# A change to a kernel

A Trainium2 kernel in Tile for eight cores. Each change is traced through the code before it is run; then its result is given, and at the end why.

## The inputs

From the reference program:

~~~python
D_MODEL = 1024
BATCH = 1
SEQ = 512
DEPTH = 2
GRID_W = 64
CTX_LEN = 256
N_MIXERS = 2
N_HEADS = 16
HEAD_DIM = D_MODEL // N_HEADS
NA_KH = 8
NA_KW = 16
SWA_KV_HEADS = 4
SWA_GROUP = N_HEADS // SWA_KV_HEADS
SWA_WINDOW = 128
SWA_BLOCK = 128
D_FF = 4 * D_MODEL
ROPE_BASE = 10000.0
NORM_EPS = 1e-6
NEG_INF = -1e30
N_NA_LAYERS = (DEPTH + 1) // 2
N_SWA_LAYERS = DEPTH // 2
kernel_name = "hybrid_natten_swa_prefix_dit"
_drawn_inputs = setup_float32
def setup_float32(seed: int = 0) -> dict:
    key = jax.random.key(0)
    ks = jax.random.split(key, 24)
    f = jnp.float32
    d = D_MODEL
    kv_w = SWA_KV_HEADS * HEAD_DIM
    def nrm(k, shape, scale):
        return jax.random.normal(k, shape, f) * scale
    return {
        "x": nrm(ks[0], (BATCH, SEQ, d), 1.0),
        "c": nrm(ks[1], (BATCH, d), 1.0),
        "ctx": nrm(ks[2], (BATCH, CTX_LEN, d), 1.0),
        "c_ctx": nrm(ks[3], (d,), 1.0),
        "ada_w": nrm(ks[4], (DEPTH, d, 6 * d), 0.5 * d ** -0.5),
        "ada_b": nrm(ks[5], (DEPTH, 6 * d), 0.02),
        "g_mix": 1.0 + nrm(ks[6], (DEPTH, d), 0.02),
        "g_mlp": 1.0 + nrm(ks[7], (DEPTH, d), 0.02),
        "mlp_w1": nrm(ks[8], (DEPTH, d, D_FF), d ** -0.5),
        "mlp_w2": nrm(ks[9], (DEPTH, D_FF, d), D_FF ** -0.5),
        "na_wqkv": nrm(ks[10], (N_NA_LAYERS, d, 3 * d), d ** -0.5),
        "na_q_gain": 1.0 + nrm(ks[11], (N_NA_LAYERS, HEAD_DIM), 0.02),
        "na_k_gain": 1.0 + nrm(ks[12], (N_NA_LAYERS, HEAD_DIM), 0.02),
        "na_rpb": nrm(ks[13], (N_NA_LAYERS, N_HEADS, 2 * NA_KH - 1, 2 * NA_KW - 1), 0.1),
        "na_wo": nrm(ks[14], (N_NA_LAYERS, d, d), d ** -0.5),
        "swa_wqkv": nrm(ks[15], (N_SWA_LAYERS, d, d + 2 * kv_w), d ** -0.5),
        "swa_q_gain": 1.0 + nrm(ks[16], (N_SWA_LAYERS, HEAD_DIM), 0.02),
        "swa_k_gain": 1.0 + nrm(ks[17], (N_SWA_LAYERS, HEAD_DIM), 0.02),
        "swa_sink": nrm(ks[18], (N_SWA_LAYERS, N_HEADS), 0.5),
        "swa_wo": nrm(ks[19], (N_SWA_LAYERS, d, d), d ** -0.5),
    }
def setup_float32(seed=0):
    import zlib
    import numpy as np
    out = dict(_drawn_inputs(seed))
    spreads = {}
    factors = {'g_mix': 8.0,
     'g_mlp': 4.422,
     'na_q_gain': 8.0,
     'na_k_gain': 8.0,
     'na_rpb': 8.0,
     'swa_q_gain': 8.0,
     'swa_k_gain': 8.0,
     'swa_sink': 8.0}
    for name, (base, spread) in spreads.items():
        noise = np.random.default_rng([zlib.crc32(name.encode()), seed]).standard_normal(out[name].shape)
        drawn = base * np.exp(spread * noise) if base else spread * noise
        out[name] = __import__('jax').numpy.asarray(drawn.astype(out[name].dtype))
    for name, factor in factors.items():
        out[name] = (out[name] * factor).astype(out[name].dtype)
    return out
def setup_inputs():
    return {k: jnp.asarray(v).astype(jnp.bfloat16) for k, v in setup_float32(0).items()}
~~~

## The kernel

This version passes the check below. Parts that the changes do not touch are left out, as marked.

~~~python
import numpy as np
import ml_dtypes
from concourse import mybir
import concourse.bass as bass
BF = mybir.dt.bfloat16
F32 = mybir.dt.float32
FR = mybir.dt.float32r
I32 = mybir.dt.int32
AF = mybir.ActivationFunctionType
ALU = mybir.AluOpType
AX = mybir.AxisListType
G8 = [list(range(8))]
ALL = ("core_a", "core_b", "hbm")
EPS = 1e-6
NEG = -1e30
MAGIC = 1597463007
def input_shard_spec():
    return {
        "c": (None, ALL),
        "c_ctx": (ALL,),
        "ada_w": (None, ALL, None),
        "na_rpb": (None, ALL, None, None),
        "na_wo": (None, None, ALL),
        "swa_wo": (None, None, ALL),
        "swa_sink": (None, ALL),
        "mlp_w1": (None, None, ALL),
        "mlp_w2": (None, ALL, None),
    }
def _consts():
# ... lines 30 to 32 left out
    p = np.arange(128)[::-1]
    ci = (p // 8)[:, None, None]
    m = np.zeros((128, 3, 32, 8), np.float32)
    for t, (c0, k0) in enumerate(((0, 0), (16, 8), (48, 32))):
        c = c0 + ci
        cs = np.clip(c - 8, 0, 48)
        kk = k0 + kc
# ... lines 40 to 56 left out
def kernel(tc, ins, outs):
    nc = tc.nc
    V, S, P, T = nc.vector, nc.scalar, nc.gpsimd, nc.tensor
# ... lines 60 to 65 left out
    with ExitStack() as es:
        ET = mybir.EngineType
        es.enter_context(tc.manual_schedule(engines={ET.PE, ET.Activation, ET.DVE}))
        pool = es.enter_context(tc.sbuf_pool(name="sb", bufs=1))
        work = es.enter_context(tc.sbuf_pool(name="wk", bufs=2))
        psp = es.enter_context(tc.psum_pool(name="ps", bufs=4))
        pss = es.enter_context(tc.psum_pool(name="pS", bufs=2))
        cnt = [0]
        def sb(shape, dt, name=None):
            cnt[0] += 1
            return pool.tile(shape, dt, name=name or f"t{cnt[0]}")
        def wk(shape, dt, tag, bufs=2):
            cnt[0] += 1
            return work.tile(shape, dt, name=f"w{cnt[0]}", tag=tag, bufs=bufs)
        def tg(shape, dt, tag):
            cnt[0] += 1
            return pool.tile(shape, dt, name=f"g{cnt[0]}", tag=tag)
        def ps(shape, dt=F32):
            cnt[0] += 1
            return psp.tile(shape, dt, name=f"p{cnt[0]}", tag="ps")
        def psS(dt=F32):
            cnt[0] += 1
            return pss.tile([128, 1024], dt, name=f"s{cnt[0]}", tag="S")
        narrow = [False]
        def aux():
            return ps([128, 512]) if narrow[0] else psS()
        def after(inst, dep):
            tc.add_manual_dep(inst.ins, dep.ins.name, mybir.DependencyInfo(
                mybir.DependencyClass.Sync, mybir.DependencyReason.DATA), reason="load order")
        def bcast(dst, src, pat, stream, kind="repeat"):
            with tc.collective(replica_groups=G8, shared_outs=[dst], sems=1, stream=stream) as cc:
                (recv,) = cc.sems
                inc = cc.remote_dma_broadcast_einops(dst, src, remote_sem=recv, **{kind: pat})
                return cc.wait_inc(recv, inc, acquire=[dst])
        AGP = "R p f -> S p R f"
# ... lines 101 to 103 left out
        big = sb([128, 512 + 768], BF, "big")
        idb, rev = big[:, 0:128], big[:, 128:256]
        mlo, mup = big[:, 256:384], big[:, 384:512]
        vc = sb([2, 128], BF, "vc")
# ... lines 108 to 125 left out
        def wq_load(m):
            return nc.sync.dma_start(out=wq0[:, :, m * 128:m * 128 + 128],
                                     in_=ins["na_wqkv"][0].rearrange("(k p) f -> p k f", p=128)[:, :, bass.ds(pid * 128 + m * 1024, 128)])
# ... lines 129 to 134 left out
        idr = sb([128, 128], FR, "idr")
        V.tensor_copy(idr[:], idb)
        epst = sb([128, 1], F32, "epst")
        V.memset(epst[:], EPS)
        vps = ps([128, 2], BF)
        T.transpose(vps[:], vc[:], idb[0:2, 0:2])
        sil = sb([128, 2], F32, "sil")
        S.activation(sil[:], vps[:], AF.Silu)
# ... lines 143 to 145 left out
        V.tensor_tensor(s4[:, 2:4], sil[:], s4[:, 0:2], ALU.subtract)
        pm = ps([128, 16, 4])
        for i in range(16):
            T.matmul(pm[:, i, :], adaw0[:, i * 128:i * 128 + 128], s4[:], start=True, stop=True)
# ... lines 150 to 159 left out
        X = sb([128, 2, 272], BF, "X")
# ... lines 161 to 166 left out
        nc.sync.dma_start(out=sinkr[:], in_=ins["swa_sink"][:, :])
        gb = sb([128, 2, 64], BF, "gb")
        nc.sync.dma_start(out=gb[:, 0, :], in_=ins["swa_q_gain"][0, :].partition_broadcast(128))
        nc.sync.dma_start(out=gb[:, 1, :], in_=ins["swa_k_gain"][0, :].partition_broadcast(128))
        rope = sb([128, 2, 4, 64], F32, "rope")
        nc.sync.dma_start(out=rope[:].rearrange("p a b c -> p (a b c)"), in_=rope_d[:, :])
        chain = [p0g, p0g]
        def chained(inst, depth=2):
            after(inst, chain[-depth])
            chain.append(inst)
        chained(nc.sync.dma_start(out=adaw0[:, 2048:4096], in_=ins["ada_w"][0, :, 2048:4096]))
        chained(nc.sync.dma_start(out=adaw0[:, 4096:6144], in_=ins["ada_w"][0, :, 4096:6144]))
        wo, w1, w2 = {}, {}, {}
        def load_layer(i):
            depth = 2 - i
            wo[i] = sb([128, 8, 128], BF)
            w1[i] = sb([128, 8, 512], BF) if i == 0 else tg([128, 8, 512], BF, "whi0")
            w2[i] = sb([128, 4, 1024], BF) if i == 0 else tg([128, 4, 1024], BF, "whi1")
            chained(nc.sync.dma_start(out=wo[i][:], in_=ins["na_wo" if i == 0 else "swa_wo"][0].rearrange("(k p) f -> p k f", p=128)), depth)
            w1v = ins["mlp_w1"][i].rearrange("(k p) f -> p k f", p=128)
            w2v = ins["mlp_w2"][i].rearrange("(k p) f -> p k f", p=128)
            for q in range(2):
                chained(nc.sync.dma_start(out=w1[i][:, q * 4:q * 4 + 4, :], in_=w1v[:, q * 4:q * 4 + 4, :]), depth)
            for q in range(2):
                chained(nc.sync.dma_start(out=w2[i][:, q * 2:q * 2 + 2, :], in_=w2v[:, q * 2:q * 2 + 2, :]), depth)
        load_layer(0)
        uG = {"C": tg([128, 8, 256], BF, "ugC"), "L": tg([128, 8, 512], BF, "ugL")}
        ms0 = {"C": sb([128, 2], F32), "L": sb([128, 4], F32)}
        def x_in(c, key, t0, g, ev):
            pt = psS(BF)
            for e in range(2):
                for j in range(2):
                    T.transpose(pt[:, e * 256 + j * 128:e * 256 + j * 128 + 128], xt[c][:, j, (g * 2 + e) * 128:(g * 2 + e) * 128 + 128], idb)
            dst = uG[key][:, g * 2:g * 2 + 2, t0 * 128:t0 * 128 + 256]
            src = pt[:, 0:512].rearrange("p (e t) -> p e t", e=2)
            if ev is V:
                V.tensor_copy(dst, src)
            else:
                S.copy(dst, src)
        def x_sq(c, key, t0):
            for j in range(2):
                sq = wk([128, 1024], BF, "sq", 1)
                S.activation(sq[:], xt[c][:, j, :], AF.Square, accum_out=ms0[key][:, t0 + j:t0 + j + 1])
        SQ = {}
        def ssq_send(c):
            pq = ps([128, 2])
            for j in range(2):
                T.matmul(pq[:, j:j + 1], SQ[c][:, j * 128:j * 128 + 128], onesc[:], start=True, stop=True)
            def post():
                own_ = sb([128, 2], F32)
                V.tensor_copy(own_[:], pq[:])
                allq = sb([128, 8, 2], F32)
                bcast(allq[:], own_[:], AGP, "q" + c)
                QQ[c] = allq
            return post
        def stats_a(ms, nt, v):
            epsms = sb([128, nt], F32)
            V.tensor_scalar(epsms[:], ms[:], EPS / 1024, EPS * EPS, ALU.mult, ALU.add)
            ln = sb([128, nt], F32)
            S.activation(ln[:], ms[:], AF.Ln, bias=epst[:], scale=1.0 / 1024)
            st2 = sb([128, nt, 2], BF)
            P.memset(st2[:], 0.0)
            S.activation(st2[:, :, v], ln[:], AF.Exp, scale=0.5)
            rstd = sb([128, nt], F32)
            S.activation(rstd[:], ln[:], AF.Exp, scale=-0.5)
            r2 = sb([128, nt], FR)
            S.activation(r2[:], ln[:], AF.Exp, scale=-1.0)
            return dict(nt=nt, rstd=rstd, r2=r2, epsms=epsms, st2=st2)
        def stats_b(st):
            nt = st["nt"]
            pr = aux()
            for j in range(nt):
                T.matmul(pr[0:2, j * 128:j * 128 + 128], st["st2"][:, j, :], idb, start=True, stop=True)
            rows = sb([2, nt * 128], BF)
            st["rows"] = rows
            return lambda: S.copy(rows[:], pr[0:2, 0:nt * 128])
        def st_a(c):
            ms = sb([128, 2], F32)
            V.tensor_reduce(ms[:], QQ[c][:].rearrange("p r j -> p j r"), AX.X, ALU.add)
            ST[c] = stats_a(ms, 2, VV[c])
        def st_b(c):
            return stats_b(ST[c])
        QQ, ST = {}, {}
        VV = {"C": 1, "A": 0, "B": 0}
        sx = {}
        for g in range(4):
            x_in("C", "C", 0, g, V)
        x_sq("C", "C", 0)
        vps = psS(BF)
        T.transpose(vps[:, 0:24], vecA[:], idb[0:24, 0:24])
        vA = sb([128, 24], F32, "vA")
        V.tensor_copy(vA[:], vps[:, 0:24])
        mod0 = sb([128, 2, 8, 2], F32, "mod0")
        V.tensor_reduce(mod0[:].rearrange("p j s v -> p (j s v)"), part0G[:].rearrange("p r f -> p f r"), AX.X, ALU.add)
        V.tensor_tensor(mod0[:], mod0[:], vA[:, 0:16].rearrange("p (j s) -> p j s", j=2).unsqueeze(3).to_broadcast([128, 2, 8, 2]), ALU.add)
        a0 = sb([128, 8, 2], F32, "a0")
        V.scalar_tensor_tensor(a0[:], mod0[:, 1], 1.0, vA[:, 16:24].unsqueeze(2).to_broadcast([128, 8, 2]), ALU.add, ALU.mult)
        sh0 = sb([128, 8, 2], BF, "sh0")
        V.tensor_copy(sh0[:], mod0[:, 0])
        def brow(shG, w, width):
            pb = aux()
            for k in range(8):
                T.matmul(pb[0:2, 0:width], shG[:, k, :], w[:, k, :], start=(k == 0), stop=(k == 7))
            r = sb([2, width], BF)
            return r, lambda: S.copy(r[:], pb[0:2, 0:width])
        def do(f):
            p = f()
            if p:
                p()
        whi, wlo = {}, {}
        def fold(v):
            whi[v] = tg([128, 8, 384], BF, f"whi{v}")
            wlo[v] = tg([128, 8, 256], BF, f"wlo{v}")
            for k in range(8):
                if v == 1 and k % 2 == 0:
                    S.activation(whi[v][:, k, :], wq0[:, k, :], AF.Copy, scale=a0[:, k, v:v + 1])
                else:
                    V.tensor_scalar(whi[v][:, k, :], wq0[:, k, :], a0[:, k, v:v + 1], None, ALU.mult)
        def fold_lo(v):
            for k in range(8):
                V.scalar_tensor_tensor(wlo[v][:, k, :], wq0[:, k, 0:256], a0[:, k, v:v + 1], whi[v][:, k, 0:256], ALU.mult, ALU.subtract)
        fold(1)
        fold_lo(1)
        fold(0)
        own = {}
        def own_mods(layer, adaw, js, stream):
            nm = len(js)
            pmS = aux()
            pm = pmS[:, 0:32 * nm].rearrange("p (s m v) -> p s m v", s=8, m=nm)
            for s in range(8):
# ... lines 297 to 304 left out
        def own_mods2(layer, rec, js):
            vT = vBT[:]
            nm = len(js)
            md = sb([128, nm, 2], F32)
            V.tensor_reduce(md[:].rearrange("p m v -> p (m v)"), rec[:].rearrange("p r f -> p f r"), AX.X, ALU.add)
            V.tensor_tensor(md[:], md[:], vT[:, layer * 6 + js[0]:layer * 6 + js[-1] + 1].unsqueeze(2).to_broadcast([128, nm, 2]), ALU.add)
            for mi, j in enumerate(js):
                own[layer, j] = md[:, mi, :]
        def amul(layer, j, grow):
            a = sb([128, 2], F32)
            V.tensor_scalar(a[:], own[layer, j], 1.0, vBT[:, grow - 24:grow - 23], ALU.add, ALU.mult)
            return a
        def gather_sh(lst, stream):
            n = len(lst)
            s_ = sb([128, n, 2], F32)
            for i, (l, j) in enumerate(lst):
                V.tensor_copy(s_[:, i, :], own[l, j])
            g = sb([128, 8, n * 2], F32)
            bcast(g[:], s_[:].rearrange("p n v -> p (n v)"), AGP, stream)
            return g
        def gather_sh2(g, n):
            res = []
            for i in range(n):
                b = sb([128, 8, 2], BF)
                V.tensor_copy(b[:], g[:, :, i * 2:i * 2 + 2])
                res.append(b)
            return res
        gqk = sb([128, 1], F32, "gqk")
        vBT = sb([128, 18], F32, "vBT")
        def vec_t():
            vps = psS(BF)
            T.transpose(vps[:, 0:18], vec[:], idb[0:18, 0:18])
            V.tensor_copy(vBT[:], vps[:, 0:18])
            V.scalar_tensor_tensor(gqk[:], vBT[:, 16:17], 0.125, vBT[:, 17:18], ALU.mult, ALU.mult)
        def warm(n):
            w = aux()
            for _ in range(n):
                T.matmul(w[:, 0:256], idb, big[:, 0:256], start=True, stop=True)
        QB = {}
        qT = {"C": sb([128, 256], FR, "qTC"), "L": tg([128, 512], FR, "qTL")}
# ... lines 345 to 348 left out
        def qkv0_hi(c, v, tiles, zs, ks):
            for k in ks:
                for z, j in zip(zs, tiles):
                    T.matmul(z[:], uG[c][:, k, j * 128:j * 128 + 128], whi[v][:, k, :], start=(k == 0), stop=False)
        def qkv0_lo(c, v, tiles, zs, ks):
            for k in ks:
                for z, j in zip(zs, tiles):
                    T.matmul(z[:, 0:256], uG[c][:, k, j * 128:j * 128 + 128], wlo[v][:, k, :], start=False, stop=False)
        def qkv0_b(c, zs, tiles):
            st = sx[c]
            for i, j in enumerate(tiles):
                T.matmul(zs[i][:], st["rows"][:, j * 128:j * 128 + 128], b0[:], start=False, stop=True)
        def qkv0_fin(c, zs, tiles, late=False):
            st = sx[c]
            nt = len(tiles)
            ss = wk([128, nt, 4], F32, f"ss{nt}")
            ln = wk([128, nt, 4], F32, f"ln{nt}")
            rq = wk([128, nt * 4], F32, f"rq{nt}")
            for i, j in enumerate(tiles):
                sq = wk([128, 256], F32, "qsq")
                S.activation(sq[:], zs[i][:, 0:256], AF.Square)
                V.tensor_reduce(ss[:, i, :], sq[:].rearrange("p (h d) -> p h d", h=4), AX.X, ALU.add)
            for i, j in enumerate(tiles):
                S.activation(ln[:, i, :], ss[:, i, :], AF.Ln, bias=st["epsms"][:, j:j + 1], scale=1.0 / 64)
            S.activation(rq[:], ln[:].rearrange("p a b -> p (a b)"), AF.Exp, scale=-0.5)
            def post():
                qns = []
                for i, j in enumerate(tiles):
                    qn = wk([128, 256], FR, "qn", 4)
                    qns.append(qn)
                    V.tensor_tensor(qn[:].rearrange("p (h d) -> p h d", h=4), zs[i][:, 0:256].rearrange("p (h d) -> p h d", h=4),
                                    rq[:, i * 4:i * 4 + 4].unsqueeze(2).to_broadcast([128, 4, 64]), ALU.mult)
                for i, j in enumerate(tiles):
                    S.activation(Vt[c, j][:], zs[i][:, 256:384], AF.Copy, scale=st["rstd"][:, j:j + 1])
                QB["q"] = qns
                return qns
            return post if late else post()
        def qkv0_tr(c, qns, tiles):
            pt = aux()
            for i, qn in enumerate(qns):
                T.matmul(pt[:, i * 128:i * 128 + 128], qn[:, 0:128], idr[:], start=True, stop=True)
                T.matmul(pt[:, 256 + i * 128:384 + i * 128], qn[:, 128:256], idr[:], start=True, stop=True)
            tok = slice(tiles[0] * 128, tiles[0] * 128 + 256)
            def post():
                S.activation(qT[c][:, tok], pt[:, 0:256], AF.Copy, scale=gqk[:])
                V.tensor_copy(kT[c][:, tok], pt[:, 256:512])
            return post
        ucnt = [0]
        class Unit:
            def __init__(self, smm, n, vts, po, hh, post, o=0):
                self.o = o
                self.smm, self.n, self.vts, self.po, self.hh, self.post = smm, n, vts, po, hh, post
                self.i = ucnt[0]
                ucnt[0] += 1
            def s(self):
                self.sp = psS()
                self.smm(self.sp)
            def mx(self):
                self.nm = wk([128, 1], F32, "nm", 4)
                V.reduce_max(self.nm[:], self.sp[:, self.o:self.o + self.n], AX.X, negate=True)
                self.pr = wk([128, 641], BF, "pr", 3)
                self.l = wk([128, 1], F32, "l", 4)
                S.activation(self.pr[:, 0:self.n], self.sp[:, self.o:self.o + self.n], AF.Exp, bias=self.nm[:], accum_out=self.l[:])
            def norm(self):
                w = len(self.vts) * 128
                V.reciprocal(self.l[:], self.l[:])
                self.pn = wk([128, 640], BF, "pn", 3)
                V.tensor_scalar(self.pn[:, 0:w], self.pr[:, 0:w], self.l[:], None, ALU.mult)
            def tr(self):
                w = len(self.vts) * 128
                tp = ps([128, w], BF)
                for t in range(len(self.vts)):
                    T.transpose(tp[:, t * 128:t * 128 + 128], self.pn[:, t * 128:t * 128 + 128], idb)
                self.PT = wk([128, 640], BF, "PT", 4)
                if self.i % 4:
                    S.copy(self.PT[:, 0:w], tp[:])
                else:
                    V.tensor_copy(self.PT[:, 0:w], tp[:])
            def pv(self):
                hh = self.hh
                if hh == 0:
                    self.po.append(ps([128, 128]))
                po = self.po[0]
                for t, vt in enumerate(self.vts):
                    T.matmul(po[hh * 64:hh * 64 + 64, :], vt, self.PT[:, t * 128:t * 128 + 128], start=(t == 0), stop=(t == len(self.vts) - 1))
        def run_units(us, fills, lag):
# ... lines 435 to 455 left out
            for p in later:
                p()
            narrow[0] = False
        oT = {c: sb([128, 256], BF, "oT" + c) for c in "CAB"}
        oG = {}
        def ag_o(c):
            oG[c] = tg([128, 8, 256], BF, "re" + c)
            bcast(oG[c][:], oT[c][:], AGP, c)
        def ev_o(c, b, last):
            def f(po):
                V.tensor_copy(oT[c][:, b * 128:b * 128 + 128], po[:])
                if last:
                    ag_o(c)
            return f
        def units_ctx():
            us = []
            for b in range(2):
                po = []
                for hh in range(2):
                    hs = slice(hh * 64, hh * 64 + 64)
                    def smm(sp, hs=hs, b=b):
                        T.matmul(sp[:, 0:256], qT["C"][hs, b * 128:b * 128 + 128], kT["C"][hs, :], start=True, stop=True)
                    us.append(Unit(smm, 256, [Vt["C", j][:, hs] for j in range(2)], po, hh, ev_o("C", b, b == 1) if hh else None))
            return us
        def units_lat():
            us = []
            for b in range(4):
# ... lines 483 to 485 left out
                for hh in range(2):
                    hs = slice(hh * 64, hh * 64 + 64)
                    def smm(sp, hs=hs, b=b, hh=hh, w0=w0):
                        q = qT["L"][hs, b * 128:b * 128 + 128]
                        T.matmul(sp[:, 0:256], rev, Bt[:, hh, (0, 1, 1, 2)[b], :], start=True, stop=False)
                        T.matmul(sp[:, 0:256], q, kT["L"][hs, w0:w0 + 256], start=False, stop=True)
                        T.matmul(sp[:, 256:512], q, kT["C"][hs, :], start=True, stop=True)
                    us.append(Unit(smm, 512, [t[:, hs] for t in (*vl, Vt["C", 0], Vt["C", 1])], po, hh,
                                   ev_o("AB"[b // 2], b % 2, b % 2 == 1) if hh else None))
            return us
        warm(10)
        zC = [ps([128, 384]) for _ in range(2)]
        qkv0_hi("C", 1, (0, 1), zC, range(8))
        for g in range(4):
# ... lines 500 to 505 left out
        fold_lo(0)
        zA = [ps([128, 384]) for _ in range(2)]
        for g in range(4):
            qkv0_hi("L", 0, (0, 1), zA, (2 * g, 2 * g + 1))
# ... lines 510 to 520 left out
        vec_t()
        zB = [ps([128, 384]) for _ in range(2)]
        HB = lambda ks: qkv0_hi("L", 0, (2, 3), zB, ks)
        LB = lambda ks: (lambda: qkv0_lo("L", 0, (2, 3), zB, ks))
# ... lines 525 to 532 left out
        def fin_b():
            qkv0_b("L", zB, (2, 3))
            return qkv0_fin("L", zB, (2, 3), True)
        def tr_b():
            do(lambda: qkv0_tr("L", QB["q"], (2, 3)))
            for i, s_ in enumerate((64, 192, 320)):
                a, b = s_ // 128, s_ // 128 + 1
                P.tensor_copy(Vs[i][0:64, :], Vt["L", a][64:128, :])
                P.tensor_copy(Vs[i][64:128, :], Vt["L", b][0:64, :])
        def mods_0():
            QB["rec"] = own_mods(0, adaw0, [2, 3, 4, 5], "m")
# ... lines 544 to 550 left out
        def mods0_a():
            own_mods2(0, QB["rec"], [2, 3, 4, 5])
            a_mlp0[0] = amul(0, 4, 38)
            g0[0] = gather_sh([(0, 3)], "m")
        def mods0_b():
            sh_m0[0] = gather_sh2(g0[0], 1)[0]
        hin = {"C": xTo["C"][:], "A": xTo["L"][:, 0:256], "B": xTo["L"][:, 256:512]}
        H, HID, PART, REC, T2 = {}, {}, {}, {}, {}
        def put_u(c, u):
            g = tg([128, 8, 256], BF, "ug" + c)
            bcast(g[:], u[:], AGP, c)
            uG[c] = g
        def put_sq(c, hn):
            SQ[c] = wk([128, 256], BF, "sqs", 3)
            S.activation(SQ[c][:], hn, AF.Square)
        def send_u(c, hn, a, v):
            u = tg([128, 256], BF, "us" + c)
            S.activation(u[:], hn, AF.Copy, scale=a[:, v:v + 1])
            put_u(c, u)
            put_sq(c, hn)
        GA = {}
        def wo_u(c, layer, a):
            v = VV[c]
            if layer not in GA:
                GA[layer] = sb([128, 2], F32)
                V.tensor_tensor(GA[layer][:], own[layer, 2], a[:], ALU.mult)
            ha = wk([128, 256], F32, "ha")
            S.activation(ha[:], hin[c], AF.Copy, scale=a[:, v:v + 1])
            py = ps([128, 256])
            for r in range(8):
                T.matmul(py[:], wo[layer][:, r, :], oG[c][:, r, :], start=(r == 0), stop=(r == 7))
            def post():
                u = tg([128, 256], BF, "us" + c)
                V.scalar_tensor_tensor(u[:], py[:], GA[layer][:, v:v + 1], ha[:], ALU.mult, ALU.add)
                put_u(c, u)
                hn = sb([128, 256], F32)
                V.scalar_tensor_tensor(hn[:], py[:], own[layer, 2][:, v:v + 1], hin[c], ALU.mult, ALU.add)
                H[c] = hn
                put_sq(c, hn[:])
            return post
        PZ = {}
        def mlp1_k(c, layer, ms):
            for m in ms:
                if m % 2 == 0:
                    PZ[c] = ps([128, 512])
                pz = PZ[c, m] = PZ[c][:, m % 2 * 256:m % 2 * 256 + 256]
                ms_ = slice(m * 128, m * 128 + 128)
                for k in range(8):
                    T.matmul(pz, w1[layer][:, k, ms_], uG[c][:, k, :], start=(k == 0 and m % 2 == 0), stop=False)
        def mlp1_b(c, layer, brows, ms):
            if c not in HID or HID[c][1] != layer:
                HID[c] = (tg([128, 4, 256], BF, "hi" + c), layer)
            hid = HID[c][0]
            for m in ms:
                T.matmul(PZ[c, m], brows[:, m * 128:m * 128 + 128], ST[c]["rows"][:], start=False, stop=(m % 2 == 1))
            def post():
                for m in ms:
                    rl = wk([128, 256], F32, "rl", 3)
                    S.activation(rl[:], PZ[c, m], AF.Relu)
                    V.tensor_tensor(hid[:, m, :], rl[:], rl[:], ALU.mult)
            return post
        def mlp1(c, layer, brows, ms):
            mlp1_k(c, layer, ms)
            return mlp1_b(c, layer, brows, ms)
        def mlp2(c, layer, s2s):
            hid = HID[c][0]
            if 0 in s2s:
                PART[c] = tg([128, 8, 256], BF, "ug" + c)
            part = PART[c]
            for s2 in s2s:
                pz = ps([128, 512])
                for e in range(2):
                    s_ = s2 * 2 + e
                    for m in range(4):
                        T.matmul(pz[:, e * 256:e * 256 + 256], w2[layer][:, m, s_ * 128:s_ * 128 + 128], hid[:, m, :], start=(m == 0), stop=(m == 3))
                dst = part[:, s2 * 2:s2 * 2 + 2, :].rearrange("p s f -> p (s f)")
                if s2 % 2:
                    V.tensor_copy(dst, pz[:])
                else:
                    S.copy(dst, pz[:])
        def a2a(c, layer):
            rec = tg([128, 8, 256], BF, "re" + c)
            bcast(rec[:], PART[c][:], A2AP, c, kind="rearrange")
            REC[c] = rec
            pr2 = psS()
            for j in range(2):
                T.matmul(pr2[:, j * 128:j * 128 + 128], ST[c]["r2"][:, j:j + 1].to_broadcast([128, 128]), idr[:], start=True, stop=True)
            t2 = tg([128, 256], F32, "t2" + c)
            S.activation(t2[:], pr2[:, 0:256], AF.Copy, scale=own[layer, 5][:, VV[c]:VV[c] + 1])
            T2[c] = t2
        def red_mm(c):
            py = ps([128, 256])
            for r in range(8):
                T.matmul(py[:], idb, REC[c][:, r, :], start=(r == 0), stop=(r == 7))
            return py
        def red(c):
            py = red_mm(c)
            tmp = wk([128, 256], F32, "rt", 3)
            V.tensor_tensor(tmp[:], py[:], T2[c][:], ALU.mult)
            return tmp
        bm = {}
        def bm0():
            bm[0], cp = brow(sh_m0[0], w1[0], 512)
            return cp
        mods_0()
        run_units(units_ctx() + units_lat(), {
            0: [LB(range(8)), lambda: do(lambda: qkv0_tr("L", qnA, (0, 1))), lambda: warm(12)],
            1: [fin_b, lambda: warm(5)],
            2: [lambda: warm(4)],
            3: [tr_b, lambda: warm(4)],
            4: [mods0_a, lambda: warm(4)],
            5: [lambda: warm(4)],
            6: [lambda: warm(4)],
            7: [mods0_b, lambda: wo_u("C", 0, a_mlp0[0])],
            8: [bm0],
            9: [lambda: ssq_send("C"), lambda: warm(4)],
            10: [lambda: mlp1_k("C", 0, (0,))],
            11: [lambda: st_a("C"), lambda: mlp1_k("C", 0, (1,))],
            12: [lambda: do(lambda: wo_u("A", 0, a_mlp0[0])), lambda: st_b("C")],
            13: [lambda: mlp1_b("C", 0, bm[0], (0, 1)), lambda: mlp1("C", 0, bm[0], (2, 3))],
        }, 2)
        a_mlp0 = a_mlp0[0]
        adaw1 = tg([128, 6144], BF, "adaw")
        wq1 = tg([128, 8, 256], BF, "wlo1")
        for q in range(3):
            chained(nc.sync.dma_start(out=adaw1[:, q * 2048:q * 2048 + 2048], in_=ins["ada_w"][1, :, q * 2048:q * 2048 + 2048]), 1)
        wv = ins["swa_wqkv"][0].rearrange("(k p) f -> p k f", p=128)
        chained(nc.sync.dma_start(out=wq1[:, :, 0:128], in_=wv[:, :, bass.ds(pid * 128, 128)]), 1)
        nc.sync.dma_start(out=wq1[:, :, 128:192], in_=wv[:, :, bass.ds((pid // 2) * 64 + 1024, 64)])
        nc.sync.dma_start(out=wq1[:, :, 192:256], in_=wv[:, :, bass.ds((pid // 2) * 64 + 1280, 64)])
        load_layer(1)
        do(lambda: wo_u("B", 0, a_mlp0))
        mlp2("C", 0, (0, 1))
        do(lambda: ssq_send("A"))
        mlp2("C", 0, (2, 3))
        a2a("C", 0)
        st_a("A")
        mlp1_k("A", 0, (0,))
        do(lambda: st_b("A"))
        mlp1_k("A", 0, (1,))
        do(lambda: mlp1_b("A", 0, bm[0], (0, 1)))
        do(lambda: ssq_send("B"))
        do(lambda: mlp1("A", 0, bm[0], (2, 3)))
        gbq = sb([128, 2, 64], F32, "gbq")
        P.tensor_scalar(gbq[:, 0, :], gb[:, 0, :], 0.125, None, ALU.mult)
        P.tensor_copy(gbq[:, 1, :], gb[:, 1, :])
        rA = sb([128, 4, 3, 64], F32, "rA")
        rB = sb([128, 4, 3, 64], F32, "rB")
        gsw = gbq[:].rearrange("p g (a s f) -> p g a s f", a=2, s=2)
        for j in range(4):
            for h_ in range(3):
                P.tensor_tensor(rA[:, j, h_], gbq[:, h_ // 2], rope[:, 0, j], ALU.mult)
                for s_ in range(2):
                    P.tensor_tensor(rB[:, j, h_].rearrange("p (a s f) -> p a s f", a=2, s=2)[:, :, s_, :],
                                    gsw[:, h_ // 2, :, 1 - s_, :],
                                    rope[:, 1, j].rearrange("p (a s f) -> p a s f", a=2, s=2)[:, :, s_, :], ALU.mult)
        h1 = sb([128, 512], F32, "h1")
        h1v = h1[:].rearrange("p (r c) -> p r c", r=8)
        def h_next(c, ci):
            ha = wk([128, 256], F32, "ha")
            S.activation(ha[:], H[c][:], AF.Copy, scale=a_mix1[:, 0:1])
            t2a = wk([128, 256], F32, "t2a")
            S.activation(t2a[:], T2[c][:], AF.Copy, scale=a_mix1[:, 0:1])
            py = red_mm(c)
            tu = wk([128, 256], F32, "rt", 3)
            V.tensor_tensor(tu[:], py[:], t2a[:], ALU.mult)
            u = tg([128, 256], BF, "us" + c)
            V.tensor_tensor(u[:], tu[:], ha[:], ALU.add)
            g = tg([128, 8, 256], BF, "ug" + c)
            bcast(g[:], u[:], AGP, c)
            uG[c] = g
            t_ = wk([128, 256], F32, "rt", 3)
            V.tensor_tensor(t_[:], py[:], T2[c][:], ALU.mult)
            hn = wk([128, 256], F32, "hn1")
            V.tensor_tensor(hn[:], t_[:], H[c][:], ALU.add)
            SQ[c] = wk([128, 256], BF, "sqs", 3)
            S.activation(SQ[c][:], hn[:], AF.Square)
            P.tensor_copy(h1v[:, :, ci * 32:ci * 32 + 32], hn[:].rearrange("p (c r) -> p r c", r=8))
        rec1 = own_mods(1, adaw1, [0, 1, 2, 3, 4, 5], "m")
        st_a("B")
        mlp2("A", 0, (0, 1))
        tC = red("C")
        hC = sb([128, 256], F32, "hC1")
        V.tensor_tensor(hC[:], tC[:], H["C"][:], ALU.add)
        mlp2("A", 0, (2, 3))
        a2a("A", 0)
        mlp1_k("B", 0, (0,))
        do(lambda: st_b("B"))
        mlp1_k("B", 0, (1,))
        do(lambda: mlp1_b("B", 0, bm[0], (0, 1)))
        own_mods2(1, rec1, [0, 1, 2, 3, 4, 5])
        a_mix1 = amul(1, 1, 37)
        a_mlp1 = amul(1, 4, 39)
        g1 = gather_sh([(1, 0), (1, 3)], "m")
        send_u("C", hC[:], a_mix1, 1)
        do(lambda: mlp1("B", 0, bm[0], (2, 3)))
        do(lambda: ssq_send("C"))
        h_next("A", 0)
        mlp2("B", 0, (0, 1))
        st_a("C")
        do(lambda: ssq_send("A"))
        mlp2("B", 0, (2, 3))
        a2a("B", 0)
        sh_q1, sh_m1 = gather_sh2(g1, 2)
        q1T = tg([128, 512], FR, "qTL")
        k1T = tg([128, 512], FR, "kTL")
        v1T = sb([64, 512], BF, "v1T")
        kcT = tg([128, 256], FR, "kTC")
        V1 = sb([128, 4, 64], BF, "V1")
        Vc = [sb([128, 64], BF) for _ in range(2)]
        ZC, FC = [], {}
        def qkv1c_k():
            for j in range(2):
                z = ps([128, 128])
                ZC.append(z)
                tok = slice(j * 128, j * 128 + 128)
                for k in range(8):
                    T.matmul(z[:], uG["C"][:, k, tok], wq1[:, k, 128:256], start=(k == 0), stop=False)
        def qkv1c_b():
            for j in range(2):
                T.matmul(ZC[j][:], ST["C"]["rows"][:, j * 128:j * 128 + 128], b_q1[:, 128:256], start=False, stop=True)
        def qkv1c_fin():
            stC = ST["C"]
            ssc = wk([128, 2], F32, "ssc")
            rq = wk([128, 2], F32, "rqc")
            for j in range(2):
                sq = wk([128, 64], F32, "csq")
                S.activation(sq[:], ZC[j][:, 0:64], AF.Square, accum_out=ssc[:, j:j + 1])
            for j in range(2):
                S.activation(ssc[:, j:j + 1], ssc[:, j:j + 1], AF.Ln, bias=stC["epsms"][:, j:j + 1], scale=1.0 / 64)
            S.activation(rq[:], ssc[:], AF.Exp, scale=-0.5)
            for j in range(2):
                S.activation(Vc[j][:], ZC[j][:, 64:128], AF.Copy, scale=stC["rstd"][:, j:j + 1])
            kns = []
            for j in range(2):
                kn = wk([128, 2, 64], FR, "kn")
                V.scalar_tensor_tensor(kn[:], ZC[j][:, 0:64].unsqueeze(1).to_broadcast([128, 2, 64]), rq[:, j:j + 1],
                                       gbq[:, 1, :].unsqueeze(1).to_broadcast([128, 2, 64]), ALU.mult, ALU.mult)
                kns.append(kn)
            FC["kn"] = kns
        def qkv1c_tr():
            pt = psS()
            for j in range(2):
                T.matmul(pt[:, j * 128:j * 128 + 128], FC["kn"][j][:].rearrange("p a d -> p (a d)"), idr[:], start=True, stop=True)
            return lambda: V.tensor_copy(kcT[:], pt[:, 0:256])
        ZS, FQ = {}, {}
        def qkv1_mm(c, js=(0, 1)):
            ZS.setdefault(c, [])
            for j in js:
                z = ps([128, 256])
                ZS[c].append(z)
                tok = slice(j * 128, j * 128 + 128)
                for k in range(8):
                    T.matmul(z[:], uG[c][:, k, tok], wq1[:, k, :], start=(k == 0), stop=False)
        def qkv1_rot(c, ci):
            st, zs = ST[c], ZS[c]
            ss = wk([128, 2, 3], F32, "ss1")
            ln = wk([128, 2, 3], F32, "ln1")
            rq = wk([128, 6], F32, "rq1")
            sw = lambda ap, s_: ap.rearrange("p (ha s f) -> p ha s f", s=2, f=16)[:, :, s_, :]
            t1s = []
            for j in range(2):
                T.matmul(zs[j][:], st["rows"][:, j * 128:j * 128 + 128], b_q1[:], start=False, stop=True)
            def squares(j):
                for h_ in range(3):
                    sq = wk([128, 64], F32, "qsq1", 3)
                    S.activation(sq[:], zs[j][:, h_ * 64:h_ * 64 + 64], AF.Square, accum_out=ss[:, j, h_:h_ + 1])
            def rotate(j):
                t1 = wk([128, 192], F32, "rt1", 4)
                t2 = wk([128, 192], F32, "rt2", 4)
                jj = ci * 2 + j
                V.tensor_tensor(t1[:], zs[j][:, 0:192], rA[:, jj].rearrange("p h d -> p (h d)"), ALU.mult)
                for s_ in range(2):
                    V.tensor_tensor(sw(t2[:], s_), sw(zs[j][:, 0:192], 1 - s_), sw(rB[:, jj].rearrange("p h d -> p (h d)"), s_), ALU.mult)
                V.tensor_tensor(t1[:], t1[:], t2[:], ALU.add)
                t1s.append(t1)
            squares(1)
            rotate(0)
            squares(0)
            rotate(1)
            for j in (1, 0):
                S.activation(ln[:, j, :], ss[:, j, :], AF.Ln, bias=st["epsms"][:, j:j + 1], scale=1.0 / 64)
            S.activation(rq[:], ln[:].rearrange("p a b -> p (a b)"), AF.Exp, scale=-0.5)
            FQ[c] = (t1s, rq)
        def qkv1_norm(c):
            st, zs = ST[c], ZS[c]
            t1s, rq = FQ[c]
            qks = [wk([128, 4, 64], FR, "qk1", 4) for _ in range(2)]
            t3 = lambda j: t1s[j][:].rearrange("p (h d) -> p h d", h=3)
            V.tensor_tensor(qks[0][:, 0:2], t3(0)[:, 0:2], rq[:, 0:2].unsqueeze(2).to_broadcast([128, 2, 64]), ALU.mult)
            for h_ in range(2):
                S.activation(qks[1][:, h_], t3(1)[:, h_], AF.Copy, scale=rq[:, 3 + h_:4 + h_])
            V.tensor_scalar(qks[0][:, 2:4], t3(0)[:, 2:3].to_broadcast([128, 2, 64]), rq[:, 2:3], None, ALU.mult)
            V.tensor_scalar(qks[1][:, 2:4], t3(1)[:, 2:3].to_broadcast([128, 2, 64]), rq[:, 5:6], None, ALU.mult)
            vvs = []
            for j in range(2):
                vv = wk([128, 64], BF, "vv", 4)
                S.activation(vv[:], zs[j][:, 192:256], AF.Copy, scale=st["rstd"][:, j:j + 1])
                vvs.append(vv)
            FQ[c] = (qks, vvs)
        def qkv1_tr(c, ci, pt, pv_):
            qks, vvs = FQ[c]
            for j in range(2):
                qkf = qks[j][:].rearrange("p a d -> p (a d)")
                T.matmul(pt[:, j * 128:j * 128 + 128], qkf[:, 0:128], idr[:], start=True, stop=True)
                T.matmul(pt[:, 256 + j * 128:256 + j * 128 + 128], qkf[:, 128:256], idr[:], start=True, stop=True)
                T.transpose(pv_[0:64, j * 128:j * 128 + 128], vvs[j][:], idb)
            nat = lambda ap: ap.rearrange("p (r c) -> p r c", r=8)[:, :, ci * 32:ci * 32 + 32]
            src = lambda ap: ap.rearrange("p (c r) -> p r c", r=8)
            def post():
                S.copy(nat(q1T[:]), src(pt[:, 0:256]))
                V.tensor_copy(nat(k1T[:]), src(pt[:, 256:512]))
                S.copy(nat(v1T[:]), src(pv_[0:64, 0:256]))
            return post
        qkv1c_k()
        b_q1, cp = brow(sh_q1, wq1, 256)
        cp()
        do(lambda: st_b("C"))
        qkv1_mm("A")
        qkv1c_b()
        qkv1c_fin()
        st_a("A")
        do(lambda: st_b("A"))
        do(qkv1c_tr)
        h_next("B", 1)
        warm(12)
        do(lambda: ssq_send("B"))
        qkv1_rot("A", 0)
        st_a("B")
        qkv1_norm("A")
        warm(10)
        qkv1_mm("B", (0,))
        do(lambda: st_b("B"))
        qkv1_mm("B", (1,))
        do(lambda: qkv1_tr("A", 0, ps([128, 512]), ps([128, 256], BF)))
        qkv1_rot("B", 1)
        qkv1_norm("B")
        warm(18)
        do(lambda: qkv1_tr("B", 1, psS(), ps([128, 256], BF)))
        warm(8)
        def v_nat():
            pt = ps([128, 4, 64], BF)
            for t in range(4):
                T.transpose(pt[:, t, :], v1T[:, t * 128:t * 128 + 128], idb[0:64, 0:64])
            return lambda: V.tensor_copy(V1[:], pt[:])
        hin = {"A": h1[:, 0:256], "B": h1[:, 256:512]}
        oT = {"A": sb([128, 256], BF, "o1A"), "B": sb([128, 256], BF, "o1B")}
        def units1(js):
            us = []
            for j in js:
                lo, hi = max(0, j - 1), min(3, j + 1)
                w = (hi - lo + 1) * 128
                po = []
                for hh in range(2):
                    hs = slice(hh * 64, hh * 64 + 64)
                    def smm(sp, hs=hs, j=j, hh=hh, lo=lo, hi=hi, w=w):
                        q = q1T[hs, j * 128:j * 128 + 128]
                        o = 512 - w
                        T.matmul(sp[:, o:512], q, k1T[hs, lo * 128:hi * 128 + 128], start=True, stop=False)
                        if j > 0:
                            T.matmul(sp[:, o:o + 128], idb, mlo, start=False, stop=(j == 3))
                        if j < 3:
                            T.matmul(sp[:, 384:512], idb, mup, start=False, stop=True)
                        T.matmul(sp[:, 512:768], q, kcT[hs, :], start=True, stop=True)
                        T.matmul(sp[:, 768:769], onesr[:], sinkr[:, hh:hh + 1], start=True, stop=True)
                    vts = [V1[:, t, :] for t in range(lo, hi + 1)] + [Vc[0][:], Vc[1][:]]
                    us.append(Unit(smm, w + 257, vts, po, hh, ev_o("AB"[j // 2], j % 2, j % 2 == 1) if hh else None, 512 - w))
            return us
        def bm1():
            bm[1], cp = brow(sh_m1, w1[1], 512)
            return cp
        run_units(units1((0, 1, 2, 3)), {
            0: [v_nat, lambda: warm(14)],
            1: [lambda: warm(5)],
            2: [lambda: warm(3)],
            3: [lambda: warm(3)],
            4: [lambda: warm(3)],
            5: [lambda: warm(3)],
            6: [lambda: warm(3)],
            7: [lambda: do(lambda: wo_u("A", 1, a_mlp1))],
            8: [lambda: do(lambda: ssq_send("A")), bm1],
        }, 2)
        b_m1 = bm[1]
        mlp1_k("A", 1, (0, 1, 2))
        st_a("A")
        do(lambda: st_b("A"))
        do(lambda: wo_u("B", 1, a_mlp1))
# ... lines 938 to 941 left out
        mlp2("A", 1, (0, 1))
        st_a("B")
        mlp2("A", 1, (2, 3))
        a2a("A", 1)
# ... lines 946 to 949 left out
        do(lambda: mlp1("B", 1, b_m1, (2, 3)))
        def final(c, ci):
            t_ = red(c)
            hf = sb([128, 256], BF)
            V.tensor_tensor(hf[:], t_[:], H[c][:], ALU.add)
            pt = ps([128, 256], BF)
            for j in range(2):
                T.transpose(pt[:, j * 128:j * 128 + 128], hf[:, j * 128:j * 128 + 128], idb)
            fin = sb([128, 2, 128], BF)
            V.tensor_copy(fin[:].rearrange("p j f -> p (j f)"), pt[:])
            fg = tg([128, 2, 8, 128], BF, ("wlo0", "ugC")[ci])
            bcast(fg[:], fin[:], "R p j f -> S p j R f", c)
            nc.sync.dma_start(out=out[0, ci * 256:ci * 256 + 256, :].rearrange("(j p) f -> p j f", p=128),
                              in_=fg[:].rearrange("p j r f -> p j (r f)"))
        mlp2("B", 1, (0, 1))
# ... lines 965 to 969 left out
~~~

## The check

Each version is built for the chip and then run in the instruction-level simulator with its race detector on. The run must end, and the outputs must be finite and agree with the reference within bounds. A version can fail by a data race, a semaphore race, a deadlock, NaN or inf, wrong values, a read of memory that it has not written, or a refusal by the build. The simulator fills memory that was never written with NaN and refuses most reads of bytes that still belong to an earlier tile. Tile gives a tile its slot at its first write; tiles of one tag take their slots in the order in which the code first writes them, while other ready work may be reordered; a deadlock over slots is found when the kernel is built.

## Change 1, to the kernel above

~~~diff
--- before.py
+++ after.py
@@ -209,12 +209,12 @@
                 S.activation(sq[:], xt[c][:, j, :], AF.Square, accum_out=ms0[key][:, t0 + j:t0 + j + 1])
         SQ = {}
         def ssq_send(c):
-            pq = ps([128, 2])
+            pq = aux()[:, 0:2]
             for j in range(2):
                 T.matmul(pq[:, j:j + 1], SQ[c][:, j * 128:j * 128 + 128], onesc[:], start=True, stop=True)
             def post():
                 own_ = sb([128, 2], F32)
-                V.tensor_copy(own_[:], pq[:])
+                V.tensor_copy(own_[:], pq)
                 allq = sb([128, 8, 2], F32)
                 bcast(allq[:], own_[:], AGP, "q" + c)
                 QQ[c] = allq
@@ -638,15 +638,15 @@
             t2 = tg([128, 256], F32, "t2" + c)
             S.activation(t2[:], pr2[:, 0:256], AF.Copy, scale=own[layer, 5][:, VV[c]:VV[c] + 1])
             T2[c] = t2
-        def red_mm(c):
-            py = ps([128, 256])
+        def red_mm(c, wide=False):
+            py = psS()[:, 0:256] if wide else ps([128, 256])[:]
             for r in range(8):
-                T.matmul(py[:], idb, REC[c][:, r, :], start=(r == 0), stop=(r == 7))
+                T.matmul(py, idb, REC[c][:, r, :], start=(r == 0), stop=(r == 7))
             return py
         def red(c):
             py = red_mm(c)
             tmp = wk([128, 256], F32, "rt", 3)
-            V.tensor_tensor(tmp[:], py[:], T2[c][:], ALU.mult)
+            V.tensor_tensor(tmp[:], py, T2[c][:], ALU.mult)
             return tmp
         bm = {}
         def bm0():
@@ -706,21 +706,25 @@
                                     rope[:, 1, j].rearrange("p (a s f) -> p a s f", a=2, s=2)[:, :, s_, :], ALU.mult)
         h1 = sb([128, 512], F32, "h1")
         h1v = h1[:].rearrange("p (r c) -> p r c", r=8)
-        def h_next(c, ci):
+        HP = {}
+        def h_pre(c):
             ha = wk([128, 256], F32, "ha")
             S.activation(ha[:], H[c][:], AF.Copy, scale=a_mix1[:, 0:1])
             t2a = wk([128, 256], F32, "t2a")
             S.activation(t2a[:], T2[c][:], AF.Copy, scale=a_mix1[:, 0:1])
-            py = red_mm(c)
+            HP[c] = ha, t2a
+        def h_next(c, ci):
+            ha, t2a = HP[c]
+            py = red_mm(c, c == "B")
             tu = wk([128, 256], F32, "rt", 3)
-            V.tensor_tensor(tu[:], py[:], t2a[:], ALU.mult)
+            V.tensor_tensor(tu[:], py, t2a[:], ALU.mult)
             u = tg([128, 256], BF, "us" + c)
             V.tensor_tensor(u[:], tu[:], ha[:], ALU.add)
             g = tg([128, 8, 256], BF, "ug" + c)
             bcast(g[:], u[:], AGP, c)
             uG[c] = g
             t_ = wk([128, 256], F32, "rt", 3)
-            V.tensor_tensor(t_[:], py[:], T2[c][:], ALU.mult)
+            V.tensor_tensor(t_[:], py, T2[c][:], ALU.mult)
             hn = wk([128, 256], F32, "hn1")
             V.tensor_tensor(hn[:], t_[:], H[c][:], ALU.add)
             SQ[c] = wk([128, 256], BF, "sqs", 3)
@@ -745,6 +749,7 @@
         send_u("C", hC[:], a_mix1, 1)
         do(lambda: mlp1("B", 0, bm[0], (2, 3)))
         do(lambda: ssq_send("C"))
+        h_pre("A")
         h_next("A", 0)
         mlp2("B", 0, (0, 1))
         st_a("C")
@@ -781,6 +786,9 @@
             S.activation(rq[:], ssc[:], AF.Exp, scale=-0.5)
             for j in range(2):
                 S.activation(Vc[j][:], ZC[j][:, 64:128], AF.Copy, scale=stC["rstd"][:, j:j + 1])
+            FC["rq"] = rq
+        def qkv1c_fin2():
+            rq = FC["rq"]
             kns = []
             for j in range(2):
                 kn = wk([128, 2, 64], FR, "kn")
@@ -868,19 +876,21 @@
         do(lambda: st_b("C"))
         qkv1_mm("A")
         qkv1c_b()
+        h_pre("B")
+        st_a("A")
         qkv1c_fin()
-        st_a("A")
+        h_next("B", 1)
         do(lambda: st_b("A"))
-        do(qkv1c_tr)
-        h_next("B", 1)
-        warm(12)
+        warm(8)
         do(lambda: ssq_send("B"))
         qkv1_rot("A", 0)
+        qkv1c_fin2()
+        qkv1_norm("A")
         st_a("B")
-        qkv1_norm("A")
-        warm(10)
+        warm(8)
         qkv1_mm("B", (0,))
         do(lambda: st_b("B"))
+        do(qkv1c_tr)
         qkv1_mm("B", (1,))
         do(lambda: qkv1_tr("A", 0, ps([128, 512]), ps([128, 256], BF)))
         qkv1_rot("B", 1)
~~~

### Trace

1. Hunks in order.
 - `ssq_send`: `pq` becomes `aux()[:, 0:2]`, tag "ps" while `narrow[0]` holds and tag "S" otherwise.
 - `red_mm(c, wide=False)` returns an AP, from tag "S" when wide; `red` drops its `[:]`.
 - `h_next` splits: `h_pre` writes `ha` and `t2a` and files them in `HP[c]`; `h_next` uses a wide tile for "B".
 - `h_pre("A")` is placed right before `h_next("A", 0)`.
 - `qkv1c_fin` splits: `rq` goes through `FC["rq"]`, and the `kn` part becomes `qkv1c_fin2`.
 - The layer-1 body is reordered: `h_pre("B")`, `st_a("A")`, `qkv1c_fin`, `h_next("B", 1)`, `st_b("A")`, `warm(8)`, `ssq_send("B")`, rot A, fin2, norm A, `st_a("B")`, `warm(8)`, z of B, `st_b("B")`, `qkv1c_tr`, and on.

2. PSUM space. `psp` has `bufs=4` tiles of at most 2 KiB per partition, so 4 banks. `pss` has `bufs=2` tiles of [128, 1024] fp32, 4 KiB each, so 4 banks. The sum is 8 of the 8 banks the Trainium skill's PSUM page gives. No tag or size is added, and a narrow `aux` still fits the one-bank "ps" slot, so the build has no new space to find.

3. Shapes of `ssq_send`. Both forms of `aux()` have 128 rows and at least 512 columns. `T.matmul(pq[:, j:j + 1], ..., start=True, stop=True)` writes columns 0 and 1 for j = 0, 1, and `V.tensor_copy(own_[:], pq)` reads only those two. No unwritten column is read. The second `start=True` clears bits in the bank, not data, as that page states, and neither column accumulates afterwards.

4. Is a tile whose Python name is gone still held while only its AP lives? `mlp1_k` overwrites `PZ[c] = ps([128, 512])` at m = 2, while `PZ[c, 0]` and `PZ[c, 1]` are slices read later by `mlp1_b`. In `mlp1_k("A", 1, (0, 1, 2))` exactly that occurs. Tile's release depends on all accessors of the tile, and those accesses come through the AP. The anonymous `aux()[:, 0:2]` and `psS()[:, 0:256]` are recorded likewise.

5. Slots of "ps" in the reordered body, by hand. PE, ACT and DVE run in code order (`manual_schedule`), so a slot freed only by a later instruction on the same engine, or by one that waits behind the write needing the slot, would lock.
 - `qkv1c_k`: ZC0, ZC1 take 2. `qkv1_mm("A")`: ZS A0, A1 take 2. All 4 are full.
 - `h_next("B", 1)`: does it ask for a fifth? `red_mm(c, c == "B")` takes tag "S" instead.
 - `st_b("A")`, `warm(8)` and `ssq_send("B")` all call `aux`, outside `run_units`, whose printed end is `narrow[0] = False`; all go to "S".
 - `qkv1_rot("A", 0)` writes the existing ZS tiles with `stop=True` and takes none.
 - `qkv1c_fin2` is the last reader of ZC (`ZC[j][:, 0:64]`), freeing 2. `qkv1_norm("A")` reads `zs[j][:, 192:256]` last, freeing 2 more.
 - `qkv1_mm("B", (0,))` takes its slot after those reads; `(1,)` takes a second. `qkv1_tr("A", 0, ps(...), ps(...))` takes two more, making 4.
 Every first write that needs a freed slot follows, in code, the reader that frees it. There is no cycle on this tag.

6. Slots of "S". In sequence: brow (`cp()` reads it at once), `st_b("C")` (read through `do`), wide `red_mm`, `st_b("A")`, warm, `pq`, warm, `st_b("B")`, `qkv1c_tr`. The wide tile has two readers, `tu` and `t_`, both in `h_next` before `st_b("A")`. The `pq` tile is read by its own post. The third tile after each holder therefore finds the holder already drained in code order.

7. `ssq_send` elsewhere. After layer-0 `run_units`, each call is wrapped in `do`, so post follows immediately. Within the fills (9 and 8), `run_units` is partly left out; if `narrow[0]` is set there, the tag is "ps" as before, and `bm0`, `st_b` go through the same `aux`. The verdict does not rest on more than that. Lines 938 to 941, 946 to 949 and 965 to 969 are left out too.

8. `red_mm` callers printed: `red` and `h_next`; both now use `py` bare, and `ps([128, 256])[:]` is an AP. Wide: 8 matmuls into columns 0 to 255, 1 KiB, inside one bank; r = 0 starts, r = 1 to 6 accumulate, r = 7 stops. `V.tensor_tensor(tu[:], py, t2a[:], ...)` has one PSUM input, as the PSUM page's one-input rule requires. `t2a` and `T2` are SBUF.

9. Names and data for the earlier `h_pre("B")`. `a_mix1` is set by `amul(1, 1, 37)` before `h_pre("A")`. `H["B"]` was set by the layer-0 `wo_u("B", ...)`; `T2["B"]` by `a2a("B", 0)`, which also sets `REC["B"]`. Could "ha" with two slots be recycled between `h_pre` and `h_next`? Between the two B calls stand only `st_a("A")` and `qkv1c_fin`, and neither allocates "ha" or "t2a". The next "ha" is `wo_u("A", 1, ...)`, whose slot was A's, read long before.

10. The `h_next("B", 1)` broadcast now precedes `st_b("A")`. Its `g` takes "ugB" after `PART["B"]`, whose last use is the a2a broadcast; layer-0 readers of `uG["B"]` end with `mlp1("B", ...)`. Stream "B" keeps a2a then gather, and "qB" still follows through SQ. PE waits here for `REC["B"]`, which every core sends before reaching its own wait, so no ring of waits between cores arises.

11. Statistics. `st_a("A")` needs `QQ["A"]`, set in the post of `ssq_send("A")` before `a2a("B", 0)`. `qkv1c_fin` reads `ST["C"]`, untouched by `st_a("A")`. Rows of A exist through `st_b("A")` before `qkv1_rot("A", 0)`. `QQ["B"]` is set before `st_a("B")`, and `ST["B"]`'s old `r2` was consumed in `a2a("B", 0)`.

12. The split fin. `FC["rq"] = rq` runs before `qkv1c_fin2`; tag "rqc" is allocated once, so nothing recycles it. `FC["kn"]` is set before `do(qkv1c_tr)`. Two "kn" tiles fit two slots. `kcT` is written there, ahead of `units1`, which reads it. The DVE reads of `ZC` against PE writes in other tiles fall in other banks, since live PSUM tiles never share one.

13. Weighing. No fault emerged. The riskiest new access is PE writing the `h_next("B", 1)` sum while four "ps" tiles are held; `py = red_mm(c, c == "B")` together with `aux` in `ssq_send` closes it, with `qkv1c_fin2` freeing ZC before `qkv1_mm("B", (0,))`. The forecast is that the version builds, ends and agrees with the reference; the remaining doubt is in the unprinted lines.

Verdict before the run: it passes the check (chance of passing: 90 in 100).

### Result

The version passed the check.

## Why change 1 passed

A near version deadlocked:

~~~text
concourse.bass_interp.DeadlockException: Deadlock detected!
Tile p408_1795 (needed by I-1796, InstMatmult from kernel.py::644) is waiting for a slot of tag 'ps' of pool 'ps' (bufs=4); all of that tag's slots are held by p388_1713, p389_1722, p394_1747, p395_1756.
If the tiles on a line above must be live at the same time, raise bufs= for their tag or give some of them another tag.
Core 0, ins I-1797, InstMatmult from kernel.py::644 deadlocked waiting for instruction I-1796, InstMatmult from kernel.py::644 to start in instruction I-1797
Core 0, ins I-1798, InstMatmult from kernel.py::644 deadlocked waiting for instruction I-1797, InstMatmult from kernel.py::644 to start in instruction I-1798
[cut]
~~~

From that version to this one:

~~~diff
--- before.py
+++ after.py
@@ -210,10 +210,10 @@
         SQ = {}
         def ssq_send(c):
-            pq = ps([128, 2])
+            pq = aux()[:, 0:2]
             for j in range(2):
                 T.matmul(pq[:, j:j + 1], SQ[c][:, j * 128:j * 128 + 128], onesc[:], start=True, stop=True)
             def post():
                 own_ = sb([128, 2], F32)
-                V.tensor_copy(own_[:], pq[:])
+                V.tensor_copy(own_[:], pq)
                 allq = sb([128, 8, 2], F32)
                 bcast(allq[:], own_[:], AGP, "q" + c)
@@ -639,13 +639,13 @@
             S.activation(t2[:], pr2[:, 0:256], AF.Copy, scale=own[layer, 5][:, VV[c]:VV[c] + 1])
             T2[c] = t2
-        def red_mm(c):
-            py = ps([128, 256])
+        def red_mm(c, wide=False):
+            py = psS()[:, 0:256] if wide else ps([128, 256])[:]
             for r in range(8):
-                T.matmul(py[:], idb, REC[c][:, r, :], start=(r == 0), stop=(r == 7))
+                T.matmul(py, idb, REC[c][:, r, :], start=(r == 0), stop=(r == 7))
             return py
         def red(c):
             py = red_mm(c)
             tmp = wk([128, 256], F32, "rt", 3)
-            V.tensor_tensor(tmp[:], py[:], T2[c][:], ALU.mult)
+            V.tensor_tensor(tmp[:], py, T2[c][:], ALU.mult)
             return tmp
         bm = {}
@@ -716,7 +716,7 @@
         def h_next(c, ci):
             ha, t2a = HP[c]
-            py = red_mm(c)
+            py = red_mm(c, c == "B")
             tu = wk([128, 256], F32, "rt", 3)
-            V.tensor_tensor(tu[:], py[:], t2a[:], ALU.mult)
+            V.tensor_tensor(tu[:], py, t2a[:], ALU.mult)
             u = tg([128, 256], BF, "us" + c)
             V.tensor_tensor(u[:], tu[:], ha[:], ALU.add)
@@ -725,5 +725,5 @@
             uG[c] = g
             t_ = wk([128, 256], F32, "rt", 3)
-            V.tensor_tensor(t_[:], py[:], T2[c][:], ALU.mult)
+            V.tensor_tensor(t_[:], py, T2[c][:], ALU.mult)
             hn = wk([128, 256], F32, "hn1")
             V.tensor_tensor(hn[:], t_[:], H[c][:], ALU.add)
~~~

The tightest place is `h_next("B", 1)`. `qkv1c_k` holds two "ps" tiles (ZC) and `qkv1_mm("A")` two more (ZS), which is all of `bufs=4`. ZC's last reader is `qkv1c_fin2`, and ZS still needs the `stop=True` matmuls of `qkv1_rot("A", 0)` and the reads of `qkv1_norm("A")`. All of these now stand after `h_next("B", 1)`, and PE, Activation and DVE keep code order under `manual_schedule`.

The line that keeps it right is `py = red_mm(c, c == "B")`, which takes the tile from tag "S". The near version had `py = red_mm(c)` with `py = ps([128, 256])`, a fifth "ps" tile. Its message says so: p408, for a matmul of `red_mm`, waits while p388, p389, p394 and p395 hold every slot; likely these are ZC and ZS in that order. PE could not reach the rotation's matmuls, and DVE could not pass the reads of `py` to reach `qkv1c_fin2`.

`pq = aux()[:, 0:2]` prevents the next such request: `ssq_send("B")` also precedes those releases, so a "ps" tile there would block as well (not run alone). The deciding rule, that a tile waits for a free slot of its tag, comes from the message; the order comes from the code.

On a chip. No chip run of this version is shown, and a pass in the simulator leaves that open.

The trace in hindsight. The forecast was right. Step 5 decided it: four "ps" slots full, the fifth request moved to "S", each release ahead of the next "ps" write.

Step 6 has false words, "The third tile after each holder". Here, with `bufs=2`, `warm(8)`, the second tile after the wide one, reuses the wide tile's slot, with `st_b("A")` between. The reads of `tu` and `t_` still precede `warm(8)` in code, so its conclusion stands.

Step 7 leaned on left-out parts of `run_units` and on unprinted lines around the second layer's MLP. The pass settles that doubt for the simulator, together with the collective order questioned in step 10.

To carry over. When a move puts a PSUM tile's last reader behind another allocation of the same tag under a fixed engine order, count the live tiles of that tag at each allocation and check that the releasing instructions come earlier in code.
